# A change to a kernel

A Trainium2 kernel in Tile. Each change is traced through the code before it is run; then its result is given, and at the end why.

## The inputs

From the reference program:

~~~python
D_MODEL = 1024
BATCH = 1
SEQ = 256
DEPTH = 2
N_MIXERS = 4
GROUP_WIDTH = D_MODEL // N_MIXERS
HEADS = 4
HEAD_DIM = GROUP_WIDTH // HEADS
CONV_WIDTH = 3
SGU_CHUNK = 128
GLA_KEY_DIM = HEAD_DIM // 2
GLA_GATE_RANK = 16
GLA_GATE_NORMALIZER = 16.0
LA_CHUNK = 16
D_FF = 2816
N_EXPERTS = 8
TOP_K = 2
D_FF_EXPERT = 3584
N_MOD = 6
N_DENSE_LAYERS = (DEPTH + 1) // 2
N_MOE_LAYERS = DEPTH // 2
EPS = 1e-6
PROJ_SIZES = (
    GROUP_WIDTH, GROUP_WIDTH, GROUP_WIDTH,
    GROUP_WIDTH, GROUP_WIDTH,
    HEADS * GLA_KEY_DIM, HEADS * GLA_KEY_DIM, GROUP_WIDTH,
    GLA_GATE_RANK, GROUP_WIDTH,
    GROUP_WIDTH, GROUP_WIDTH, GROUP_WIDTH, GROUP_WIDTH,
)
IN_PROJ_WIDTH = sum(PROJ_SIZES)
N_EVEN = (DEPTH + 1) // 2
N_ODD = DEPTH // 2
RMS_EPS = 1e-6
GDN_HEADS = 4
GDN_DK = 128
GDN_DV = 128
GDN_QK_W = GDN_HEADS * GDN_DK
GDN_V_W = GDN_HEADS * GDN_DV
GDN_CONV = 4
GDN_CHUNK = 64
POOL_WINDOWS = (2, 4, 8, 16)
POOL_GROUPS = len(POOL_WINDOWS)
POOL_GROUP_W = 128
ATT_DH = 128
def setup_inputs(seed=0):
    out = dict(first_inputs(seed))
    for name, value in second_inputs(seed + 1).items():
        if name != "x":
            out[name + "_2"] = value
    return out
def setup_inputs(seed=0):
    import zlib
    import numpy as np
    out = dict(_drawn_inputs(seed))
    spreads = {}
    factors = {'norm_mix_g': 2.978,
     'norm_ffn_g': 3.814,
     'final_norm_g': 2.713,
     'sgu_norm_g': 8.0,
     'sgu_b': 8.0,
     'gla_b_gate': 6.918,
     'gla_norm_g': 8.0,
     'hgrn_lower_bounds': 5.284,
     'hgrn_norm_g': 8.0,
     'ada_b_2': 3.76,
     'norm_mix_2': 8.0,
     'norm_ffn_2': 6.972,
     'gdn_norm_2': 8.0,
     'pool_scale_2': 2.834,
     'att_q_norm_2': 8.0,
     'att_k_norm_2': 21.583,
     'ffn_conv_b_2': 26.535}
    for name, (base, spread) in spreads.items():
        noise = np.random.default_rng([zlib.crc32(name.encode()), seed]).standard_normal(out[name].shape)
        drawn = base * np.exp(spread * noise) if base else spread * noise
        out[name] = jnp.asarray(drawn.astype(out[name].dtype))
    for name, factor in factors.items():
        out[name] = (out[name] * factor).astype(out[name].dtype)
    return out
~~~

## The kernel

This version passes the check below. Parts that the changes do not touch are left out, as marked.

~~~python
from contextlib import ExitStack
import numpy as np
import concourse.bass as bass
import concourse.tile as tile
from concourse import mybir
F32 = mybir.dt.float32
F32R = mybir.dt.float32r
U32 = mybir.dt.uint32
AF = mybir.ActivationFunctionType
ALU = mybir.AluOpType
AX = mybir.AxisListType
PSUM = bass.MemoryType.PSUM
P = 128
T = 256
D = 1024
KD = D // P
DFF = 2816
EPS = 1e-6
FILL = [0, 3, 3, 0, 3, 3, 3, 0, 0]
RATE = [1.0, 0.85, 0.5, 0.0, 0.5, 0.5, 0.6, 0.0]
VEC = [True, False, True]
STATS = (29, 43, 57)
ATT = (4, 11, 19, 25, 31, 37)
ATT_LAST = (4, 9, 15, 21, 25, 31)
POOL_FIRST = [4, 5, 6, 7, 0, 1, 2, 3]
CONV_LAST = [4, 5, 6, 7, 2, 3, 0, 1]
def f32(ap):
    return ap.bitcast(F32)
class Net:
    def __init__(self, tc, ctx, A, off):
        self.at, self.block = {}, 0
        self.acc_tag = "acc"
        self.tc, self.nc, self.A, self.off = tc, tc.nc, A, off
        self.cp = ctx.enter_context(tc.tile_pool(name="cp", bufs=1))
        self.st = ctx.enter_context(tc.tile_pool(name="st", bufs=3))
        self.sm = ctx.enter_context(tc.tile_pool(name="smalls", bufs=2))
        self.pp = ctx.enter_context(tc.tile_pool(name="pp", bufs=2, space=PSUM))
        self.pos, self.early = {}, {}
        self.cst = {}
        self.ph, self.ph_name, self.ph_ops = None, "", []
        self.bgq, self.rate, self.credit, self.vector = [], 0.0, 0.0, False
    def c(self, name):
        g, o, w = self.off[name]
        return self.cst[g][:, o : o + w]
    def room_const(self, g, tag=None, pool=None):
        w = self.A[g].shape[1]
        self.cst[g] = (pool or self.cp).tile([P, w], F32, tag=tag or g, name=g, bufs=1)
    def load_const(self, g, tag=None, pool=None):
        self.room_const(g, tag, pool)
        self.nc.scalar.dma_start(self.cst[g], self.A[g])
    SETS = {"e": "natural_log_exp_and_others", "s": "silu_and_others", "g": "sigmoid_and_others"}
    def phase(self, name):
        if name == self.ph_name:
            return
        with ExitStack() as es:
            for o in self.ph_ops:
                es.enter_context(self.tc.issue_after(o.ins))
            self.ph = self.nc.scalar.preload_act_table_set(self.SETS[name])
        self.ph_name, self.ph_ops = name, []
    def act(self, out, in_, func, **kw):
        self.phase({AF.Exp: "e", AF.Ln: "e", AF.Silu: "s", AF.Sigmoid: "g"}[func])
        if self.ph is None:
            self.ph_ops.append(self.nc.scalar.activation(out, in_, func, **kw))
            return
        with self.tc.issue_after(self.ph.ins):
            self.ph_ops.append(self.nc.scalar.activation(out, in_, func, **kw))
    def raw(self, name, w=2048, tile=None):
        p = self.pos.get(name, 0)
        self.pos[name] = p + P * w
        t = self.st.tile([P, 2048], F32, tag="raw", name="raw", bufs=4) if tile is None else tile
        self.nc.sync.dma_start(t[:, :w], self.A[name][p : p + P * w].rearrange("(p w) -> p w", p=P))
        return t
    def split(self, hi, lo, src):
        self.nc.scalar.activation(hi, src, AF.Copy)
        self.nc.vector.tensor_sub(lo, src, f32(hi))
    def chunk(self, name, w=2048, half=1024, t=None):
        if self.early.get(name):
            return self.early[name].pop(0)
        t = self.raw(name, w) if t is None else t
        halves = []
        for o in range(0, w, half):
            n = min(half, w - o)
            hi = self.st.tile([P, 1024], F32R, tag="whi", name="whi", bufs=3)
            lo = self.st.tile([P, 1024], F32R, tag="wlo", name="wlo", bufs=3)
            self.split(hi[:, :n], lo[:, :n], t[:, o : o + n])
            halves.append((hi, lo))
        def at(c, n):
            hi, lo = halves[c // half]
            c %= half
            return hi[:, c : c + n], lo[:, c : c + n]
        return at
    def ahead(self, name, *widths):
        self.early[name] = [self.chunk(name, w) for w in widths]
    def psum(self, tag="mm", shape=(P, 2, 256), bufs=3):
        return self.pp.tile(list(shape), F32, tag=tag, name=tag, bufs=bufs)
    def small(self, shape=(P, 512)):
        return self.psum("x", shape, 4)
    def mm(self, out, lhsT, rhs, start=True, stop=True):
        self.nc.tensor.matmul(out, lhsT, rhs, start=start, stop=stop)
    def mm3(self, out, ahi, alo, bhi, blo, first, last):
        self.mm(out, ahi, bhi, first, False)
        self.mm(out, ahi, blo, False, False)
        self.mm(out, alo, bhi, False, last)
    def step(self):
        self.block += 1
        f = self.at.pop(self.block, None)
        if f:
            f()
    def dense(self, name, nm, rhs, evac, tail=False):
        rhi, rlo = rhs
        nk = rhi.shape[1]
        total, g, ps = nm * nk, 0, None
        while g < total:
            n = min(16, total - g)
            w = self.chunk(name, n * P)
# ... lines 116 to 137 left out
        at = [(m // 2, m % 2) for m in range(6)] + [(3, 0), (4, 0)]
# ... lines 139 to 157 left out
    def dense_tok(self, name, h, evac):
        w = self.chunk(name)
        ps = self.psum()
        for t in range(2):
            tk = slice(t * P, t * P + P)
            for k in range(KD):
                self.mm3(ps[:, t], h[0][:, k, tk], h[1][:, k, tk], *w(k * 256, 256), k == 0, k == KD - 1)
        evac(ps)
        self.background()
    def silu_c(self, name):
        t = self.sm.tile([P, KD], F32, tag="sc", name="sc")
        self.act(t, self.c(name), AF.Silu)
        cs = self.cp.tile([P, KD, 32], F32, name=f"cs_{name}")
        self.nc.gpsimd.memset(cs, 0.0)
        self.nc.gpsimd.tensor_copy(cs[:, :, 0], t)
        return cs
    def ada_job(self, wname, q, cs, bias):
        mod = self.cp.tile([P, 16], F32, name=f"mod_{wname}_{q}")
        self.bgq.append(dict(mod=mod, w=wname, cs=cs, bias=bias, k=0, ps=None, acc=None, begun=False))
        return mod
    def ada_chunk(self, vector):
# ... lines 179 to 182 left out
        if vector:
            fresh = j["acc"] is None
            if fresh:
                j["acc"] = self.wk.tile([P, 2048], F32, tag=self.acc_tag, name="acc", bufs=1)
# ... lines 187 to 194 left out
        if k == KD - 1:
            self.ada_flush(True)
            rows = self.sm.tile([P, 512], F32, tag="adar", name="adar", bufs=1)
# ... lines 198 to 205 left out
            self.bgq.pop(0)
    def ada_sum(self, j, lhsT, w, last):
        if not j["begun"]:
            j["ps"] = self.psum("ada", (P, 512), 1)
        for g in range(4):
            self.mm(j["ps"][32 * g : 32 * g + 32, :], lhsT, w[:, g * 512 : g * 512 + 512], not j["begun"], last)
        j["begun"] = True
    def ada_flush(self, last=False):
        j = self.bgq[0] if self.bgq else None
        if j and j["acc"] is not None:
            self.ada_sum(j, self.c("ones")[:, :32], j["acc"], last)
            j["acc"] = None
    def background(self, n=None, vector=None):
        self.credit += self.rate if n is None else n
        vector = self.vector if vector is None else vector
        while self.credit >= 1.0:
            self.credit -= 1.0
            if self.bgq:
                self.ada_chunk(vector)
    def need(self, mod):
        while any(j["mod"] is mod for j in self.bgq):
            self.background(1)
    def square(self, j):
        q = self.sm.tile([P, T], F32, tag="sq", name="sq", bufs=4)
        self.nc.scalar.activation(q, self.xT[:, j], AF.Square)
        if j in (0, 6, 7):
            self.sacc = [q] if j == 0 else self.sacc + [q]
        else:
            s = self.sm.tile([P, T], F32, tag="sacc", name="sacc")
            self.nc.vector.tensor_add(s, self.sacc[0], q)
            self.sacc = [s]
        return q
    def update(self, gate):
        def evac(m0, ps, n=2):
            for i in range(n):
                m = m0 + i
                self.nc.vector.scalar_tensor_tensor(
                    out=self.xT[:, m], in0=ps[:, i], scalar=gate[:, m : m + 1], in1=self.xT[:, m],
                    op0=ALU.mult, op1=ALU.add)
                self.square(m)
        return evac
    def rstd(self):
        ps = self.small()
        for i, s in enumerate(self.sacc):
            self.mm(ps[:, :T], self.c("ones"), s, i == 0, i == 2)
        r = self.sm.tile([P, T], F32, tag="rs", name="rs")
        self.act(r, ps[:, :T], AF.Ln, bias=self.epsc, scale=1.0 / D)
        self.act(r, r, AF.Exp, scale=-0.5)
        return r
    def gain(self, scale, g):
        a = self.sm.tile([P, KD], F32, tag="gain", name="gain")
        self.nc.vector.scalar_tensor_tensor(out=a, in0=scale, scalar=1.0, in1=g, op0=ALU.add, op1=ALU.mult)
        return a
    def square_between(self, j):
        if j == 0:
            self.gg = self.sm.tile([P, KD], F32, tag="gg", name="gg", bufs=1)
            self.nc.vector.tensor_mul(self.gg, self.c("fng"), self.c("fng"))
            self.nc.vector.tensor_scalar_add(self.gg, self.gg, EPS)
            self.pboth = self.small((P, T))
        q = self.square(j)
        self.mm(self.pboth, self.gg[:, j : j + 1].to_broadcast([P, P]), q, j == 0, j == KD - 1)
    def rstd_between(self):
        r = self.sm.tile([P, T], F32, tag="rs", name="rs")
        self.act(r, self.pboth, AF.Ln, bias=self.epsq, scale=1.0 / D)
        self.act(r, r, AF.Exp, scale=-0.5)
        return r
    def norm(self, a, b, r=None, fill=0):
# ... lines 273 to 275 left out
        hhi = self.cp.tile([P, KD, T], F32R, tag="hhi", name="hhi")
        hlo = self.cp.tile([P, KD, T], F32R, tag="hlo", name="hlo")
        for j in range(KD):
            bj = b[:, j : j + 1]
            t = self.sm.tile([P, T], F32, tag="ht", name="ht", bufs=3)
# ... lines 281 to 284 left out
    def lower_bounds(self):
        nc = self.nc
        a = self.c("hlb").rearrange("p (r b) -> p r b", r=2)
        m = self.sm.tile([P, 2], F32, name="lbm")
        nc.vector.tensor_max(m, a[:, 0], a[:, 1])
        e = self.sm.tile([P, 2, 2], F32, name="lbe")
# ... lines 291 to 297 left out
        lb = self.cp.tile([P, 2, 2], F32, name="lb")
        oml = self.cp.tile([P, 2, 2], F32, name="oml")
# ... lines 300 to 304 left out
    def tmp(self):
        return self.wk.tile([P, 2, T], F32, tag="tmp", name="tmp", bufs=4)
    def mix_a(self, L, h):
        nc, c, wk = self.nc, lambda n: self.c(f"{n}{L}"), self.wk
        W = f"w_in{L}"
        yhi = wk.tile([P, 8, T], F32R, name="yhi")
        ylo = wk.tile([P, 8, T], F32R, name="ylo")
        lq = wk.tile([P, 3, T], F32, name="lq")
        lk = wk.tile([P, 3, T], F32, name="lk")
        la = wk.tile([P, 3, T], F32, name="la")
# ... lines 315 to 318 left out
        ag = self.sm.tile([P, T], F32, tag="ht", name="ag", bufs=3)[:16]
# ... lines 320 to 324 left out
        ex = wk.tile([P, 3, T], F32, name="ex")
# ... lines 326 to 329 left out
        sr = wk.tile([P, 4, T], F32, name="sr")
        def ev_r(i):
            def ev(m0, ps):
                s = sr[:, 2 * i : 2 * i + 2]
                self.act(s, ps, AF.Sigmoid)
                nc.vector.tensor_mul(s, s, ps)
            return ev
        self.dense(W, 2, h, ev_r(0))
        self.dense(W, 2, h, ev_r(1))
        def ev_qk(m0, ps):
            nc.scalar.mul(lq[:, 0], ps[:, 0], 32.0 ** -0.5)
            nc.scalar.copy(lk[:, 0], ps[:, 1])
        self.dense(W, 2, h, ev_qk)
        self.dense(W, 2, h, lambda m0, ps: nc.scalar.copy(lq[:, 1:3], ps))
        vt = wk.tile([P, 2, 2, 256], F32, name="vt")
# ... lines 345 to 355 left out
        bb = wk.tile([P, 3, T], F32, name="bb")
# ... lines 357 to 359 left out
        half = lambda t: t.rearrange("p b (n j i) -> p (b n) j i", j=2, i=16)
        bc = lambda i: ch(bb)[:, :, i : i + 1].to_broadcast([P, 24, 32])
        hb_ = ch(bb)[:, :, 15:16].to_broadcast([P, 24, 16])
        eb = wk.tile([P, 3, T], F32, name="eb")
        ks = wk.tile([P, 3, T], F32, name="ks")
        qm0 = wk.tile([P, 2, 4, P], F32, name="qm0")
        qm1 = wk.tile([P, 2, 2, 2, P], F32, name="qm1")
        qx0 = wk.tile([P, 4, 8, 16], F32, name="qx0")
        qx1 = wk.tile([P, 2, 2, 8, 16], F32, name="qx1")
# ... lines 369 to 392 left out
        ke = wk.tile([P, 2, 3 * P], F32, name="ke")
# ... lines 394 to 398 left out
        S = wk.tile([P, 3, 8, 64], F32, name="S")
# ... lines 400 to 434 left out
        for vi in range(2):
            for hp in range(2):
# ... lines 437 to 448 left out
                sq = self.sm.tile([P, T], F32, tag="ht", name="osq", bufs=3)
# ... lines 450 to 452 left out
                rs = self.sm.tile([P, T], F32, tag="rs", name="ors")
                self.act(rs, pn, AF.Ln, bias=self.epsc)
                self.act(rs, rs, AF.Exp, scale=-0.5)
                yo = self.sm.tile([P, T], F32, tag="ht", name="oy", bufs=3)
# ... lines 457 to 463 left out
        def ev_v(ps):
            for t in range(2):
                st = self.sm.tile([P, 6], F32, name="bst")
                nc.vector.bn_stats(st, ps[:, t])
                mv = self.sm.tile([P, 2], F32, name="bmv")
                nc.vector.bn_aggr(mv, st)
                rs = self.sm.tile([P, 1], F32, name="brs")
                self.act(rs, mv[:, 1:2], AF.Ln, bias=self.epsc)
                self.act(rs, rs, AF.Exp, scale=-0.5)
                nc.vector.tensor_scalar(out=vn[:, t], in0=ps[:, t], scalar1=mv[:, 0:1], scalar2=rs, op0=ALU.subtract, op1=ALU.mult)
# ... lines 474 to 485 left out
        def ev_u(m0, ps):
            nc.vector.tensor_mul(ys, ys, ps)
            self.split(yhi[:, 2:4], ylo[:, 2:4], ys)
        self.dense(W, 2, h, ev_u)
        cc, yc = self.tmp(), self.tmp()
        cz = wk.tile([P, 2, T + 2], F32, name="cz")
        nc.gpsimd.memset(cz[:, :, 0:2], 0.0)
        self.dense(W, 2, h, lambda m0, ps: nc.scalar.copy(cc, ps))
        def ev_x(m0, ps):
            nc.vector.tensor_mul(cz[:, :, 2:], cc, ps)
            w = c("convw").rearrange("p (k b) -> p k b", b=2)
            for b in range(2):
                nc.vector.tensor_scalar_mul(yc[:, b], cz[:, b, 2:], w[:, 2, b : b + 1])
                for k in (1, 0):
                    nc.vector.scalar_tensor_tensor(out=yc[:, b], in0=cz[:, b, k : k + T], scalar=w[:, k, b : b + 1],
                                                   in1=yc[:, b], op0=ALU.mult, op1=ALU.add)
        self.dense(W, 2, h, ev_x)
        def ev_b(m0, ps):
            nc.vector.tensor_mul(yc, yc, ps)
            self.split(yhi[:, 0:2], ylo[:, 0:2], yc)
        self.dense(W, 2, h, ev_b)
        return yhi, ylo
    def ffn(self, h, name_up, name_dn, gate):
        nc = self.nc
        ghi = self.wk.tile([P, 22, T], F32R, name="ghi")
        glo = self.wk.tile([P, 22, T], F32R, name="glo")
        s = {}
        def ev(m0, ps):
            if m0 % 4 == 0:
                s[0] = self.wk.tile([P, 2, T], F32, tag="sil", name="sil", bufs=2)
                self.act(s[0], ps, AF.Silu)
            else:
                g = self.wk.tile([P, 2, T], F32, tag="gf", name="gf", bufs=2)
                nc.vector.tensor_mul(g, s[0], ps)
                i = (m0 // 4) * 2
                self.split(ghi[:, i : i + 2], glo[:, i : i + 2], g)
        self.dense(name_up, 44, h, ev)
        self.dense(name_dn, 8, (ghi, glo), self.update(gate), True)
    def split_router(self):
        self.rhi = self.cp.tile([P, 64], F32R, name="rhi")
        self.rlo = self.cp.tile([P, 64], F32R, name="rlo")
        self.split(self.rhi, self.rlo, self.c("router"))
    def route(self, h):
# ... lines 529 to 531 left out
        x = [wk.tile([P, 2, D], F32R, name=n, bufs=1) for n in ("xhi", "xlo")]
# ... lines 533 to 543 left out
        lt = self.sm.tile([P, T], F32, tag="ht", name="lt", bufs=3)[:8]
# ... lines 545 to 548 left out
        lg = wk.tile([P, 2, 8], F32, name="lg")
        nc.vector.tensor_copy(lg, pt[:, :16].rearrange("p (t e) -> p t e", t=2))
        mx = wk.tile([P, 2, 8], F32, name="mx")
        ix = wk.tile([P, 2, 8], U32, name="ix")
# ... lines 553 to 555 left out
        fx = wk.tile([P, 2, 8], F32, name="fx")
        nc.vector.tensor_copy(fx, ix)
        w2 = wk.tile([P, 2, 2], F32, name="w2")
# ... lines 559 to 563 left out
        oh = wk.tile([P, 2, 2, 8], F32, name="oh")
        sel = wk.tile([P, 2, 8], F32, name="sel")
        comb = wk.tile([P, 2, 8], F32, name="comb")
# ... lines 567 to 576 left out
        rm = wk.tile([P, 2, 8], F32, name="rm")
        cn = wk.tile([P, 2, 8], F32, name="cn")
        nc.vector.tensor_copy(cn, prv[:, 1])
        nc.vector.tensor_scalar_add(rm[:, 0], prv[:, 0, 0], 1.0)
        nc.vector.scalar_tensor_tensor(out=rm[:, 1], in0=prv[:, 0, 1], scalar=1.0, in1=cn[:, 0], op0=ALU.add, op1=ALU.add)
        nc.vector.tensor_mul(rm, rm, sel)
        nc.vector.tensor_scalar_add(rm, rm, -1.0)
        nc.vector.tensor_add(cn[:, 0], cn[:, 0], cn[:, 1])
        big = wk.tile([P, 1], F32, name="big")
        nc.vector.reduce_max(big, cn[:, 0], axis=AX.X)
        most = wk.tile([P, 1], mybir.dt.int32, name="most")
# ... lines 588 to 591 left out
        rmT = wk.tile([8, T], F32, name="rmT", bufs=1)
        nc.vector.tensor_copy(rmT, pt[:8, :T])
        return dict(comb=comb, rm=rm, rmT=rmT, most=most, xhi=xhi, xlo=xlo)
    def experts(self, R, gate, slot0, weights, done=None):
        nc, wk = self.nc, self.wk
        ns = slot0 // P
        E, later = {}, []
        flat = lambda t: t.rearrange("p a b -> p (a b)")
        def choose(e):
            oh = wk.tile([P, 2, 2, P], F32R, tag="oh2", name="oh2", bufs=2)
            for t in range(2):
                for i in range(2):
                    nc.vector.tensor_scalar(out=oh[:, t, i], in0=self.c("iota")[:, slot0 : slot0 + P],
                                            scalar1=R["rm"][:, t, e + i : e + i + 1], scalar2=None, op0=ALU.is_equal)
            E["oh"] = oh
            E["g"] = [wk.tile([P, KD, 2 * P], F32R, tag=n, name=n, bufs=1) for n in ("ghi", "glo")]
        def gather(j):
            ps = self.small((P, 2, 256))
            for i in range(2):
                w = slice((j + i) * P, (j + i) * P + P)
                for t in range(2):
                    self.mm(ps[:, i], R["xhi"][:, t, w], flat(E["oh"][:, t]), t == 0, False)
                    self.mm(ps[:, i], R["xlo"][:, t, w], flat(E["oh"][:, t]), False, t == 1)
            self.split(*(x[:, j : j + 2] for x in E["g"]), ps)
        def place(e):
            pb = self.small()
            self.mm(pb[:, :T], self.c("ident")[:8, e : e + 1].to_broadcast([8, P]), R["rmT"])
            put = wk.tile([P, T], F32R, tag="put", name="put", bufs=2)
            nc.vector.tensor_scalar(out=put, in0=pb[:, :T], scalar1=self.c("slot")[:, ns : ns + 1], scalar2=None, op0=ALU.is_equal)
            pw = self.small()
            for t in range(2):
                self.mm(pw[:, 0:1], f32(E["oh"][:, t, e % 2]), R["comb"][:, t, e : e + 1], t == 0, t == 1)
            wc = wk.tile([P, 1], F32, tag="wc", name="wc", bufs=2)
            nc.vector.tensor_copy(wc, pw[:, 0:1])
            E["put"], E["wc"] = put, wc
        def lead(e):
            if e % 2 == 0:
                later.append(lambda: choose(e))
                later.extend(lambda j=j: gather(j) for j in range(0, KD, 2))
            later.append(lambda: place(e))
        def scatter(yhi, ylo, put, m):
            ps = self.small((P, 2, 256))
            for i in range(2):
                w = slice((m + i) * P, (m + i) * P + P)
                self.mm(ps[:, i], yhi[:, w], put, True, False)
                self.mm(ps[:, i], ylo[:, w], put, False, True)
            for i in range(2):
                nc.vector.scalar_tensor_tensor(
                    out=self.xT[:, m + i], in0=ps[:, i], scalar=gate[:, m + i : m + i + 1], in1=self.xT[:, m + i],
                    op0=ALU.mult, op1=ALU.add)
        def run(n):
            for _ in range(min(n, len(later))):
                later.pop(0)()
        lead(0)
        run(len(later))
        for e in range(8):
            ghi, glo = E["g"]
            put, wc = E["put"], E["wc"]
            es = slice((e % 2) * P, (e % 2) * P + P)
            def up():
                ps = self.psum("mm", (P, 512))
                for q in range(2):
                    w = self.chunk("moe_up", t=next(weights))
                    for i in range(4):
                        k = q * 4 + i
                        self.mm3(ps, ghi[:, k, es], glo[:, k, es], *w(i * 512, 512), k == 0, k == KD - 1)
                    run(1)
                return ps
            acc = []
            def turn(s):
                pt = self.small((P, 4, P))
                for i in range(4):
                    nc.tensor.transpose(pt[:, i], s[:, i * P : i * P + P], self.c("ident"))
                thi = wk.tile([P, 4, P], F32R, tag="thi", name="thi", bufs=2)
                tlo = wk.tile([P, 4, P], F32R, tag="tlo", name="tlo", bufs=2)
                self.split(thi, tlo, pt)
                return thi, tlo
            def down(g, thi, tlo, s=None):
                if g == 0:
                    acc.extend(self.small() for _ in range(2))
                for q in range(2):
                    w = self.chunk("moe_dn", t=next(weights))
                    last = g == 6 and q == 1
                    for n, i in [(0, 0), (0, 1), (1, 0), (1, 1)] if last else [(0, 0), (1, 0), (0, 1), (1, 1)]:
                        k = q * 2 + i
                        self.mm3(acc[n], thi[:, k], tlo[:, k], *w(i * 1024 + n * 512, 512), g == 0 and k == 0, g == 6 and k == 3)
                    if s is not None and q == 0:
                        t = turn(s)
                    run(2)
                return None if s is None else (g + 1, *t)
            prev = None
            for g in range(7):
                pa, pb = up(), up()
                s = wk.tile([P, 512], F32, tag="sil", name="sil", bufs=2)
                self.act(s, pa, AF.Silu)
                nc.vector.tensor_mul(s, s, pb)
                if g == 6 and e < 7:
                    lead(e + 1)
                prev = down(*prev, s) if prev else (0, *turn(s))
            down(*prev)
            run(len(later))
            yhi = wk.tile([P, D], F32R, tag="yhi", name="yhi", bufs=1)
            ylo = wk.tile([P, D], F32R, tag="ylo", name="ylo", bufs=1)
            for n in range(2):
                w = slice(n * 512, n * 512 + 512)
                self.ph_ops.append(nc.scalar.activation(yhi[:, w], acc[n], AF.Copy, scale=wc))
                nc.vector.scalar_tensor_tensor(out=ylo[:, w], in0=acc[n], scalar=wc, in1=f32(yhi[:, w]), op0=ALU.mult, op1=ALU.subtract)
            later.extend(lambda m=m, a=(yhi, ylo, put): scatter(*a, m) for m in range(0, KD, 2))
        for m in range(0, KD + 2, 2):
            run(1)
            for i in range(2):
                if done and m:
                    done(m - 2 + i)
    def moe_weights(self, tiles):
        for n in ("moe_up", "moe_dn"):
            self.pos[n] = 0
        names = []
        for e in range(8):
            for g in range(7):
                names += ["moe_up"] * 4 + ["moe_dn"] * (2 if g else 0)
            names += ["moe_dn"] * 2
        q, ahead = [], (yield)
        while ahead is not None:
            if ahead < 0:
                p = self.pos[names[len(q) - 1]] - P * 2048
                self.nc.sync.dma_start(q[-1], self.A[names[len(q) - 1]][p : p + P * 2048].rearrange("(p w) -> p w", p=P))
            for _ in range(ahead):
                q.append(self.raw(names[len(q)], tile=tiles(len(q))))
            ahead = yield q[-1]
        for i in range(len(names)):
            if i >= len(q):
                q.append(self.raw(names[i], tile=tiles(i)))
            yield q[i]
    def moe_spare(self, tag):
        return self.cp.tile([P, 2048], F32, tag=tag, name="raw3")
    def moe_start(self):
        def tiles(i):
            i %= 11
            if i < 2:
                return self.pre.tile([P, 2048], F32, tag="pre", name="raw2")
            if i < 6:
                return self.st.tile([P, 2048], F32, tag="raw", name="raw", bufs=4)
            if i < 9:
                return self.wk.tile([P, 2048], F32, tag="raw2", name="raw2", bufs=3)
            return self.moe_spare("hlo" if i == 9 else "hhi")
        self.first = self.moe_weights(tiles)
        next(self.first)
        self.first.send(2)
    def moe(self, h, gate, done):
        first = self.first
        first.send(3)
        R = self.route(h)
        first.send(2)
        most = self.nc.values_load(R["most"][0:1, 0:1], min_val=0, max_val=T)
        pos = dict(self.pos)
        self.phase("s")
        self.ph, self.ph_ops = None, []
        with self.tc.If(most > self.cap):
            spare = first.send(0)
            more = self.moe_weights(lambda i: spare)
            next(more)
            self.experts(R, gate, P, more)
            self.pos = pos
            first.send(-1)
        self.pos, self.ph_ops = pos, []
        self.experts(R, gate, 0, first, done)
        self.ahead("ev_in", 64, 2048)
    def rms(self, sq, n, scale):
        pn = self.small()
        self.mm(pn[:, :n], self.c("ones"), sq)
        r = self.wk.tile([P, 512], F32, tag="rms", name="rms", bufs=1)
        self.act(r[:, :n], pn[:, :n], AF.Ln, bias=self.epsc, scale=scale)
        self.act(r[:, :n], r[:, :n], AF.Exp, scale=-0.5)
        return r[:, :n]
    def mix_even(self, h):
        nc, c, wk = self.nc, self.c, self.wk
        mm, ident = self.mm, self.c("ident")
        W = "ev_in"
        H = 4
        qkv = wk.tile([P, 12, T], F32, name="qkv")
        wcv = c("ecv").rearrange("p (k b) -> p k b", b=12)
        flat = lambda t: t.rearrange("p a b -> p (a b)")
        def ev_qkv(base):
            def ev(m0, ps):
                a = wk.tile([P, 2, T], F32, tag="cacc", name="cacc", bufs=2)
                for i in range(2):
                    b = base + m0 + i
                    nc.scalar.activation(a[:, i], ps[:, i], AF.Copy, scale=wcv[:, 3, b : b + 1])
                    for s in (1, 2, 3):
                        nc.vector.scalar_tensor_tensor(out=a[:, i, s:], in0=ps[:, i, : T - s], scalar=wcv[:, 3 - s, b : b + 1],
                                                       in1=a[:, i, s:], op0=ALU.mult, op1=ALU.add)
                self.act(qkv[:, base + m0 : base + m0 + 2], a, AF.Silu)
            return ev
# ... lines 785 to 788 left out
        ba = wk.tile([8, T], F32, tag="rms", name="ba")
# ... lines 790 to 794 left out
        be = wk.tile([P, 2, H], F32, name="be")
# ... lines 796 to 798 left out
        z = wk.tile([P, 2, H], F32, name="za")
        nc.vector.tensor_add(z, ptv[:, :, 4:8], c("dtb").unsqueeze(1).to_broadcast([P, 2, H]))
        za = wk.tile([P, 2, H], F32, name="zb")
# ... lines 802 to 805 left out
        ea = wk.tile([P, H], F32, name="ea")
        self.act(ea, c("alog"), AF.Exp)
        g = wk.tile([P, 2, H], F32, name="g")
# ... lines 809 to 813 left out
        gc = wk.tile([P, 2, H], F32, name="gc")
        nc.vector.tensor_copy(gc, pg[:, :8].rearrange("p (t h) -> p t h", t=2))
        kd = wk.tile([P, 2, H], F32, name="kd")
        nc.vector.tensor_sub(kd, pg[:, 8:16].rearrange("p (t h) -> p t h", t=2), gc)
        self.act(kd, kd, AF.Exp)
        bg = wk.tile([P, 2, H], F32, name="bg")
        self.act(bg, gc, AF.Exp)
        nc.vector.tensor_mul(bg, bg, be)
        dT = wk.tile([P, 2, H, P], F32, name="dT")
        eG = wk.tile([P, 2, H, P], F32, name="eG")
# ... lines 824 to 835 left out
        for b in range(0, 8, 2):
            o = flat(qkv[:, b : b + 2])
            sq = wk.tile([P, 2, T], F32, tag="m1", name="csq", bufs=2)
# ... lines 839 to 842 left out
        kbg = wk.tile([P, 2, H, P], F32, name="kbg")
        kdec = wk.tile([P, 2, H, P], F32, name="kdec")
        vb = wk.tile([P, 2, H, P], F32, name="vb")
        LT = wk.tile([P, 2, H, P], F32, name="LT")
        inT = dT
        Tm = wk.tile([P, 2, H, P], F32, name="Tm")
        Um = wk.tile([P, 2, H, P], F32, name="Um")
        bcs = lambda m: m.unsqueeze(1).to_broadcast([P, H, P])
        for t in range(2):
# ... lines 852 to 861 left out
            kb = wk.tile([P, H, P], F32, tag="m1", name="kb", bufs=2)
# ... lines 863 to 867 left out
            lb = wk.tile([P, H, P], F32, tag="lb", name="lb", bufs=2)
# ... lines 869 to 878 left out
        for lv in range(1, 6):
            for t in range(2):
                lb = wk.tile([P, H, P], F32, tag="lb", name="lb", bufs=2)
# ... lines 882 to 885 left out
                m1 = wk.tile([P, H, P], F32, tag="m1", name="m1", bufs=2)
# ... lines 887 to 900 left out
        yhi = wk.tile([P, 8, T], F32R, tag="yhi", name="yhi", bufs=1)
        ylo = wk.tile([P, 8, T], F32R, name="ylo")
        zs = wk.tile([P, H, T], F32, name="zs")
        self.dense(W, 4, h, lambda m0, ps: self.act(zs[:, m0 : m0 + 2], ps, AF.Silu))
        PD = 16
        px = wk.tile([P, H, PD + T], F32, name="px")
        pa = wk.tile([P, H, PD + T], F32, name="pa")
# ... lines 908 to 911 left out
        pb = wk.tile([P, 3, PD + T], F32, name="pb")
# ... lines 913 to 918 left out
        for gi, x in enumerate(pooled):
            hd = wk.tile([P, PD], F32, tag="phd", name="phd", bufs=2)
# ... lines 921 to 924 left out
        for gi in range(0, 4, 2):
# ... lines 926 to 928 left out
            pl = wk.tile([P, 2, T], F32, tag="cacc", name="pl", bufs=2)
# ... lines 930 to 949 left out
        S = wk.tile([P, H, P], F32, tag="lb", name="S", bufs=2)
# ... lines 951 to 978 left out
        for b in range(0, 4, 2):
            sq = wk.tile([P, 2, T], F32, tag="m1", name="csq", bufs=2)
# ... lines 981 to 987 left out
    def mix_odd(self, h):
        nc, c, wk, mm = self.nc, self.c, self.wk, self.mm
        yhi = wk.tile([P, 8, T], F32R, name="yhi")
        ylo = wk.tile([P, 8, T], F32R, name="ylo")
        gqk = wk.tile([P, 1], F32, name="gqk")
        nc.vector.scalar_tensor_tensor(out=gqk, in0=c("aqn"), scalar=128.0 ** -0.5, in1=c("akn"), op0=ALU.mult, op1=ALU.mult)
        flat = lambda t: t.rearrange("p a b -> p (a b)")
        self.ones_r = wk.tile([P, P], F32R, name="onesr")
        nc.scalar.activation(self.ones_r, c("ones"), AF.Copy)
        def head(hd):
            q = wk.tile([P, 3, T], F32, tag="q", name="q", bufs=2)
            k = wk.tile([P, 3, T], F32, tag="k", name="k", bufs=2)
            v = wk.tile([P, 2, 3 * P], F32, tag="v", name="v", bufs=2)
            slope = 2.0 ** -(hd + 1)
            sqs, pos, S, pTs = {}, {}, {}, {}
            def ev(m0, ps):
                gi = m0 // 2
                sq = wk.tile([P, 2, T], F32, tag="sq", name="sq", bufs=2)
                nc.scalar.activation(sq, ps, AF.Square)
                sqs[gi] = [wk.tile([P, 2, T], F32R, tag=f"sq{i}", name="sq", bufs=2) for i in range(2)]
                self.split(*sqs[gi], sq)
                pos[gi] = ps
            def scale(gi):
                pr = self.small()
                for i in range(2):
                    mm(pr, self.ones_r, flat(sqs[gi][i]), i == 0, i == 1)
                r = wk.tile([P, 2, T], F32, tag="rms", name="rms", bufs=2)
                self.act(flat(r), pr, AF.Ln, bias=self.epsc, scale=1.0 / 128.0)
                self.act(r, r, AF.Exp, scale=-0.5)
                nc.vector.tensor_mul(q[:, gi], pos[gi][:, 0], r[:, 0])
                nc.vector.scalar_tensor_tensor(out=k[:, gi], in0=pos[gi][:, 1], scalar=gqk, in1=r[:, 1], op0=ALU.mult, op1=ALU.mult)
            def scores(t):
                n = 128 * (t + 1)
                s = S[t] = wk.tile([P, 3 * n], F32, tag=f"s{t}", name="s", bufs=2)
# ... lines 1022 to 1030 left out
                m = wk.tile([P, 1], F32, tag="m", name="m", bufs=2)
                nc.vector.tensor_reduce(out=m, in_=s, axis=AX.X, op=ALU.max, negate=True)
                l = wk.tile([P, 1], F32, tag="l", name="l", bufs=2)
# ... lines 1034 to 1036 left out
            def transposed(t):
                nb = 3 * (t + 1)
                pTs[t] = wk.tile([P, nb, P], F32, tag=f"pT{t}", name="pT", bufs=2)
                for b0 in range(0, nb, 4):
                    b1 = min(nb, b0 + 4)
                    pt = self.small((P, 4, P))
                    for b in range(b0, b1):
                        nc.tensor.transpose(pt[:, b - b0], S[t][:, b * P : b * P + P], c("ident"))
                    nc.vector.tensor_copy(pTs[t][:, b0:b1], pt[:, : b1 - b0])
            def outputs(t):
                nb = 3 * (t + 1)
                po = self.small((P, P))
                for b in range(nb):
                    gi, st = divmod(b, t + 1)
                    mm(po, v[:, st, gi * P : gi * P + P], pTs[t][:, b], b == 0, b == nb - 1)
                o = wk.tile([P, P], F32, tag="o", name="o", bufs=2)
                nc.scalar.copy(o, po)
                tk = slice(t * P, t * P + P)
                self.split(yhi[:, hd, tk], ylo[:, hd, tk], o)
# ... lines 1056 to 1077 left out
        self.at, self.block = then, 0
        return yhi, ylo
    def ffn2(self, h, L, gate):
        nc, wk, c = self.nc, self.wk, self.c
        ghi = wk.tile([P, 22, T], F32R, name="ghi")
        glo = wk.tile([P, 22, T], F32R, name="glo")
        cw = c(f"fcw{L}").rearrange("p (k b) -> p k b", b=22)
        s = {}
        def ev(m0, ps):
            j = (m0 // 4) * 2
            if m0 % 4 == 0:
                s[0] = wk.tile([P, 2, T], F32, tag="sil", name="sil", bufs=2)
# ... lines 1090 to 1097 left out
            else:
                g = wk.tile([P, 2, T], F32, tag="gf", name="gf", bufs=2)
# ... lines 1100 to 1104 left out
    def start(self):
        nc = self.nc
        self.load_const("k0")
        self.xT = self.cp.tile([P, KD, T], F32, name="xT")
# ... lines 1109 to 1112 left out
        self.epsc = self.cp.tile([P, 1], F32, name="epsc")
        nc.vector.memset(self.epsc, EPS)
        self.epsq = self.cp.tile([P, 1], F32, name="epsq")
        nc.vector.memset(self.epsq, EPS * EPS)
        self.onec = self.cp.tile([P, 1], F32, name="onec")
# ... lines 1118 to 1120 left out
    def load_rest(self):
        for g in ("k1", "l0", "s0"):
            self.nc.sync.dma_start(self.cst[g], self.A[g])
    def jobs(self):
        self.jobs = [[self.ada_job(f"w_ada{L}", q, self.cs1, self.c(f"bada{L}")[:, q * 16 : q * 16 + 16]) for q in range(3)]
                     for L in range(2)]
        self.jobs += [[self.ada_job(f"w_ada_2{L}", q, self.cs2, self.c(f"bada_2{L}")[:, q * 16 : q * 16 + 16]) for q in range(3)]
                      for L in range(2)]
    def first_block(self, ctx, stop=99):
# ... lines 1130 to 1133 left out
        for L in range(2):
            if L == 1:
                self.pre = ctx.enter_context(tc.tile_pool(name="pre", bufs=2))
# ... lines 1137 to 1143 left out
            with ExitStack() as es:
                self.wk = es.enter_context(tc.tile_pool(name=f"wk_m{L}", bufs=1))
                if L == 0:
                    self.lower_bounds()
                self.sc = self.wk.tile([P, 2, 2, 4, P], F32, name="sc")
                nc.gpsimd.memset(self.sc, 0.0)
                self.vector = L == 0 and VEC[0]
                y = self.mix_a(L, h)
                if stop == 10 + L:
                    return self.dump(y)
                self.vector = L == 0 and VEC[1]
                self.need(m1)
                if L == 1:
# ... lines 1157 to 1160 left out
                self.ada_flush()
                self.vector = False
                if L == 0:
                    self.ahead("ffn_up", 2048)
            self.need(m2)
            if L == 1:
                self.first.send(4)
            if stop == 20 + L:
                return self.dumpx()
            with ExitStack() as es:
                self.wk = es.enter_context(tc.tile_pool(name=f"wk_f{L}", bufs=1))
                h = self.norm(self.gain(m2[:, 0:8], c(f"nffn{L}")), m1[:, 8:16], fill=FILL[2 * L + 1])
                if L == 0:
                    self.load_const("l1", "layer")
                    self.rate, self.vector = RATE[1], True
                    self.ffn(h, "ffn_up", "ffn_dn", m2[:, 8:16])
                    self.ahead("w_in1", P, 2048)
                    self.ada_flush()
                    self.vector = False
                else:
                    self.rate = 0.0
# ... lines 1182 to 1184 left out
    def second_block(self, stop=99):
        tc, nc, c = self.tc, self.nc, self.c
        for L in range(2):
# ... lines 1188 to 1202 left out
            with ExitStack() as es:
                self.wk = es.enter_context(tc.tile_pool(name=f"wk_s{L}", bufs=1))
# ... lines 1205 to 1219 left out
            with ExitStack() as es:
                self.wk = es.enter_context(tc.tile_pool(name=f"wk_g{L}", bufs=1))
# ... lines 1222 to 1230 left out
        self.nc.sync.dma_start(self.A["out"], self.xT)
    def run(self, stop=99, only=None):
        self.start()
        if only != 2:
            with ExitStack() as ctx:
                self.first_block(ctx, stop)
            if stop in (10, 20, 30, 11, 21, 31):
                return
        else:
            del self.bgq[:6]
            self.load_rest()
            for j in range(KD):
                self.square_between(j)
        self.second_block(stop)
    def dump(self, pair):
        o = self.cp.tile([P, 8, T], F32, name="dbg")
        self.nc.vector.tensor_add(o, f32(pair[0]), f32(pair[1]))
        self.nc.sync.dma_start(self.A["out"], o)
    def dumpx(self):
        self.nc.sync.dma_start(self.A["out"], self.xT)
def _blocks(w):
    k, n = w.shape
    return w.reshape(k // P, P, n // P, P).transpose(2, 0, 1, 3)
def _chunks(b):
    return [b[i : i + 16].transpose(1, 0, 2).ravel() for i in range(0, len(b), 16)]
def _pairs(w):
    b = _blocks(w)
    m, k = b.shape[:2]
    return b.reshape(m // 2, 2, k, P, P).transpose(0, 2, 1, 3, 4).reshape(-1, P, P)
def _fm(w):
    return _chunks(_pairs(w))
def _late(w, order=range(8)):
    b = _blocks(w)[:, list(order)]
    first = b[:, :4].transpose(1, 0, 2, 3).reshape(-1, P, P)
    rest = b[:6, 4:].reshape(3, 2, 4, P, P).transpose(0, 2, 1, 3, 4).reshape(-1, P, P)
    return _chunks(np.concatenate([first, rest, b[6:, 4:].reshape(-1, P, P)]))
def _tail(w):
    return _chunks(np.concatenate([_pairs(w[:, : -2 * P]), _blocks(w)[-2:].reshape(-1, P, P)]))
def _updown(a, b):
    a, b = (_pairs(w).reshape(11, 16, P, P) for w in (a, b))
    return np.concatenate(_chunks(np.stack([a, b], 1).reshape(-1, P, P)))
def _tm(w):
    k, n = w.shape
    return [w.reshape(k // P, P, n).transpose(1, 0, 2).ravel()]
def _cols(v):
    return v.reshape(-1, P).T
def pack(inp):
    i = {k: np.asarray(v) for k, v in inp.items()}
    A, groups, off = {}, {}, {}
    def put(g, name, arr):
        a = np.ascontiguousarray(arr, dtype=np.float32)
        at = sum(x.shape[1] for x in groups.setdefault(g, []))
        groups[g].append(a)
        off[name] = (g, at, a.shape[1])
# ... lines 1285 to 1297 left out
    put("k1", "mscan", np.tile((np.arange(T) % 32 != 0), (P, 1)))
    put("l1", "router", i["moe_router"][0].reshape(KD, P, 8).transpose(1, 0, 2).reshape(P, 64))
    put("l1", "iota", np.tile(np.arange(T), (P, 1)))
    put("l1", "sutri", ar[:, None] < ar[None])
    put("l1", "slot", np.stack([ar, ar + P], 1))
    for L in range(2):
# ... lines 1304 to 1311 left out
        put(l, f"og{L}", np.stack([np.tile(i["gla_norm_g"][L], 2), np.tile(i["hgrn_norm_g"][L], 2)], 1))
# ... lines 1313 to 1326 left out
    put("s0", "alog", np.tile(i["gdn_a_log_2"][0], (P, 1)))
    put("m0", "dtb", np.tile(i["gdn_dt_bias_2"][0], (P, 1)))
    put("m0", "gdn", _cols(i["gdn_norm_2"][0]))
    same = ar[:, None] // 64 == ar[None] // 64
# ... lines 1331 to 1336 left out
    put("m0", "pinv", np.tile((np.float32(1) / cnt).reshape(1, -1), (P, 1)))
# ... lines 1338 to 1346 left out
        A[g] = np.concatenate(arrs, 1)
# ... lines 1348 to 1378 left out
def kernel(**inputs):
# ... lines 1380 to 1383 left out
    A, feed = {}, {}
    for name, a in arrays.items():
        feed[f"in_{name}_dram"] = a
        A[name] = nc.dram_tensor(f"in_{name}_dram", a.shape, mybir.dt.from_np(a.dtype), kind="ExternalInput").ap()
    A["out"] = nc.dram_tensor("out_0_dram", (P, KD, T), F32, kind="ExternalOutput").ap()
# ... lines 1389 to 1395 left out
~~~

## The check

Each version is built for the chip and then run in the instruction-level simulator with its race detector on. The run must end, and the outputs must be finite and agree with the reference within bounds. A version can fail by a data race, a semaphore race, a deadlock, NaN or inf, wrong values, a read of memory that it has not written, or a refusal by the build. The simulator fills memory that was never written with NaN and refuses most reads of bytes that still belong to an earlier tile. Tile gives a tile its slot at its first write; tiles of one tag take their slots in the order in which the code first writes them, while other ready work may be reordered; a deadlock over slots is found when the kernel is built.

## Change 1, to the kernel above

~~~diff
--- before.py
+++ after.py
@@ -26,10 +26,32 @@
 CONV_LAST = [4, 5, 6, 7, 2, 3, 0, 1]
 def f32(ap):
     return ap.bitcast(F32)
+class Stream:
+    def __init__(self, net, tiles):
+        self.net, self.tiles, self.i, self.t = net, tiles, 0, []
+        names = []
+        for e in range(8):
+            for g in range(7):
+                names += ["moe_up"] * 4 + ["moe_dn"] * (2 if g else 0)
+            names += ["moe_dn"] * 2
+        self.names = names
+    def read(self, i):
+        name = self.names[i]
+        p = self.names[:i].count(name) * P * 2048
+        self.net.nc.sync.dma_start(self.t[i], self.net.A[name][p : p + P * 2048].rearrange("(p w) -> p w", p=P))
+    def load(self, n):
+        for _ in range(n):
+            self.t.append(self.tiles(len(self.t)))
+            self.read(len(self.t) - 1)
+    def take(self):
+        if self.i == len(self.t):
+            self.load(1)
+        self.i += 1
+        return self.t[self.i - 1]
 class Net:
     def __init__(self, tc, ctx, A, off):
         self.at, self.block = {}, 0
-        self.acc_tag = "acc"
+        self.acc_tag, self.frugal = "acc", False
         self.tc, self.nc, self.A, self.off = tc, tc.nc, A, off
         self.cp = ctx.enter_context(tc.tile_pool(name="cp", bufs=1))
         self.st = ctx.enter_context(tc.tile_pool(name="st", bufs=3))
@@ -73,18 +95,23 @@
     def split(self, hi, lo, src):
         self.nc.scalar.activation(hi, src, AF.Copy)
         self.nc.vector.tensor_sub(lo, src, f32(hi))
-    def chunk(self, name, w=2048, half=1024, t=None):
+    def chunk(self, name, w=2048, half=1024, src=None):
         if self.early.get(name):
             return self.early[name].pop(0)
-        t = self.raw(name, w) if t is None else t
+        t = src() if src else self.raw(name, w)
         halves = []
-        for o in range(0, w, half):
+        def add():
+            o = len(halves) * half
             n = min(half, w - o)
             hi = self.st.tile([P, 1024], F32R, tag="whi", name="whi", bufs=3)
             lo = self.st.tile([P, 1024], F32R, tag="wlo", name="wlo", bufs=3)
             self.split(hi[:, :n], lo[:, :n], t[:, o : o + n])
             halves.append((hi, lo))
+        while len(halves) * half < w and not self.frugal:
+            add()
         def at(c, n):
+            while len(halves) <= c // half:
+                add()
             hi, lo = halves[c // half]
             c %= half
             return hi[:, c : c + n], lo[:, c : c + n]
@@ -595,7 +622,7 @@
     def experts(self, R, gate, slot0, weights, done=None):
         nc, wk = self.nc, self.wk
         ns = slot0 // P
-        E, later = {}, []
+        E, later = dict(wc=None), []
         flat = lambda t: t.rearrange("p a b -> p (a b)")
         def choose(e):
             oh = wk.tile([P, 2, 2, P], F32R, tag="oh2", name="oh2", bufs=2)
@@ -643,19 +670,18 @@
             for _ in range(min(n, len(later))):
                 later.pop(0)()
         lead(0)
-        run(len(later))
+        run(3)
         for e in range(8):
             ghi, glo = E["g"]
-            put, wc = E["put"], E["wc"]
             es = slice((e % 2) * P, (e % 2) * P + P)
             def up():
                 ps = self.psum("mm", (P, 512))
                 for q in range(2):
-                    w = self.chunk("moe_up", t=next(weights))
+                    w = self.chunk("moe_up", src=weights.take)
                     for i in range(4):
                         k = q * 4 + i
                         self.mm3(ps, ghi[:, k, es], glo[:, k, es], *w(i * 512, 512), k == 0, k == KD - 1)
-                    run(1)
+                    run(1 if E["wc"] else 3)
                 return ps
             acc = []
             def turn(s):
@@ -670,8 +696,8 @@
                 if g == 0:
                     acc.extend(self.small() for _ in range(2))
                 for q in range(2):
-                    w = self.chunk("moe_dn", t=next(weights))
-                    last = g == 6 and q == 1
+                    w = self.chunk("moe_dn", src=weights.take)
+                    last = g == 6 and q == 1 and not self.frugal
                     for n, i in [(0, 0), (0, 1), (1, 0), (1, 1)] if last else [(0, 0), (1, 0), (0, 1), (1, 1)]:
                         k = q * 2 + i
                         self.mm3(acc[n], thi[:, k], tlo[:, k], *w(i * 1024 + n * 512, 512), g == 0 and k == 0, g == 6 and k == 3)
@@ -685,8 +711,10 @@
                 s = wk.tile([P, 512], F32, tag="sil", name="sil", bufs=2)
                 self.act(s, pa, AF.Silu)
                 nc.vector.tensor_mul(s, s, pb)
-                if g == 6 and e < 7:
-                    lead(e + 1)
+                if g == 6:
+                    put, wc = E["put"], E["wc"]
+                    if e < 7:
+                        lead(e + 1)
                 prev = down(*prev, s) if prev else (0, *turn(s))
             down(*prev)
             run(len(later))
@@ -702,26 +730,6 @@
             for i in range(2):
                 if done and m:
                     done(m - 2 + i)
-    def moe_weights(self, tiles):
-        for n in ("moe_up", "moe_dn"):
-            self.pos[n] = 0
-        names = []
-        for e in range(8):
-            for g in range(7):
-                names += ["moe_up"] * 4 + ["moe_dn"] * (2 if g else 0)
-            names += ["moe_dn"] * 2
-        q, ahead = [], (yield)
-        while ahead is not None:
-            if ahead < 0:
-                p = self.pos[names[len(q) - 1]] - P * 2048
-                self.nc.sync.dma_start(q[-1], self.A[names[len(q) - 1]][p : p + P * 2048].rearrange("(p w) -> p w", p=P))
-            for _ in range(ahead):
-                q.append(self.raw(names[len(q)], tile=tiles(len(q))))
-            ahead = yield q[-1]
-        for i in range(len(names)):
-            if i >= len(q):
-                q.append(self.raw(names[i], tile=tiles(i)))
-            yield q[i]
     def moe_spare(self, tag):
         return self.cp.tile([P, 2048], F32, tag=tag, name="raw3")
     def moe_start(self):
@@ -734,26 +742,24 @@
             if i < 9:
                 return self.wk.tile([P, 2048], F32, tag="raw2", name="raw2", bufs=3)
             return self.moe_spare("hlo" if i == 9 else "hhi")
-        self.first = self.moe_weights(tiles)
-        next(self.first)
-        self.first.send(2)
+        self.first = Stream(self, tiles)
+        self.first.load(2)
     def moe(self, h, gate, done):
         first = self.first
-        first.send(3)
+        first.load(3)
         R = self.route(h)
-        first.send(2)
+        first.load(2)
         most = self.nc.values_load(R["most"][0:1, 0:1], min_val=0, max_val=T)
-        pos = dict(self.pos)
+        up0 = self.chunk("moe_up", src=first.take)
         self.phase("s")
         self.ph, self.ph_ops = None, []
         with self.tc.If(most > self.cap):
-            spare = first.send(0)
-            more = self.moe_weights(lambda i: spare)
-            next(more)
-            self.experts(R, gate, P, more)
-            self.pos = pos
-            first.send(-1)
-        self.pos, self.ph_ops = pos, []
+            spare, self.frugal = first.t[-1], True
+            self.experts(R, gate, P, Stream(self, lambda i: spare))
+            first.read(len(first.t) - 1)
+            self.frugal = False
+        self.ph_ops = []
+        self.early["moe_up"] = [up0]
         self.experts(R, gate, 0, first, done)
         self.ahead("ev_in", 64, 2048)
     def rms(self, sq, n, scale):
@@ -1164,7 +1170,7 @@
                     self.ahead("ffn_up", 2048)
             self.need(m2)
             if L == 1:
-                self.first.send(4)
+                self.first.load(4)
             if stop == 20 + L:
                 return self.dumpx()
             with ExitStack() as es:
~~~

### Trace

1. Hunks in order.
- `Stream`: replaces the generator; writes tiles `self.t[i]` by SP DMA from `moe_up`/`moe_dn` at offset `names[:i].count(name) * P * 2048`.
- `__init__`: adds `self.frugal`.
- `chunk`: `src` callable; in frugal mode the `whi`/`wlo` halves (bufs=3 each) are made at first use.
- `experts` head: `E["wc"]` starts None; `run(3)`; `put, wc` no longer read at the top.
- `up`: `weights.take`; `run(1 if E["wc"] else 3)`.
- `down`: `weights.take`; `last` order off when frugal.
- `g == 6`: `put, wc` captured before `lead(e + 1)`.
- `moe_weights` removed; `moe_start` and `first_block` call `load`.
- `moe`: `up0` split before the If (two `whi`, two `wlo` slots), handed over in `self.early`; the If body runs frugal on `spare`.

2. Are the stream offsets and preloads kept? Loads are 2 + 4 + 3 + 2 = 11 tiles, indices 0..10, as before, matching `i %= 11`. Per expert `names` holds 4, then 6 × 6, then 2: 42 entries. Index 0..3 give up offsets 0..3, index 8 gives dn offset 0, index 10 gives up offset 8. These equal the old running `self.pos`. `up0` takes index 0; the main pass pops it from `self.early` without calling `src`, so the next `take` returns index 1. `self.early["moe_up"] = [up0]` is set after the If, so the If body does not pop it. The removed generator carried no waits of its own. The indexing is unchanged.

3. Is `spare` restored? `spare = first.t[-1]` is tile 10, tag `hhi`. The inner `Stream` writes it at each `take`, and `first.read(10)` reloads up offset 8 at the end of the body. If the branch is skipped, the original load stands. The value is right in both cases.

4. Do `whi`/`wlo` slots suffice inside the If? `up0` holds 2 of 3 slots of each tag, with readers only after the If. One slot is left. In frugal `up`, `w(i * 512, 512)` has c = 0, 512, 1024, 1536, so half 0 is used by i = 0, 1 and half 1 is added at i = 2; half 0 has no later reader. In frugal `down` the order is (0,0), (1,0), (0,1), (1,1), c = 0, 512, 1024, 1536, monotone. The `last` order (c = 0, 1024, 512, 1536) would need both halves, and `not self.frugal` turns it off. Each `add` waits only on matmuls already written. The next `take` overwrites `spare` after both splits of the previous chunk are traced, since half 1 is added before the chunk ends. One slot is enough on the printed lines.

5. Is splitting `up0` before the If blocked? The earlier users of `whi`/`wlo` have their matmuls before this point, and tile 0 (`pre`) was loaded in `moe_start`. Whether `route` takes chunks lies in left-out lines; its readers would precede this line in any case. No cycle shows.

6. Does the delayed `lead(0)` keep gathers ahead of their readers? `later` = choose, gather(0), gather(2), gather(4), gather(6), place(0). `run(3)` runs choose, gather(0), gather(2), so `E["g"]` exists and blocks 0..3 are written. First `up`, q = 0 reads k = 0..3. Then `E["wc"]` is None, so `run(3)` runs gather(4), gather(6), place(0). q = 1 reads k = 4..7, now written. The reads follow their writes.

7. PSUM during that stretch. `ps` of tag `mm` is an open group in its own tile; gathers and `place` use tag `x` (bufs=4), with `acc` not yet allocated (it comes at `down` g == 0). At most `pb` and `pw` and gather tiles rotate, each released after its evacuation. No shortage and no shared bank.

8. Are `put, wc` captured for the right expert? For e = 0, place(0) ran in step 6; at g == 6 `E` still holds expert 0's pair, since `lead(1)` only queues after the capture. place(e + 1) runs in the following `down` calls or `run(len(later))`, so at e + 1, g == 6, `E` holds its pair; the same for e = 7. Both tags have bufs=2, and the old tiles were live over the same span. The values match.

9. What does `E["wc"]` hold at `run(1 if E["wc"] else 3)` after the first call? `place` ends with `E["put"], E["wc"] = put, wc`, where `wc` is the tile from `wk.tile([P, 1], F32, tag="wc", ...)`. At e = 0, g = 0, q = 0 the test is on None. At q = 1 it is a truth test on the tile object itself. The passing code never tests a tile this way in the printed lines: it writes `j["acc"] is None`, `j["acc"] is not None`, `t is None`; `if prev` tests a tuple, `if j` a dict. A plain Python object is truthy; one with a length is truthy at 128 rows; one that defines its own truth test could raise at build time. The Trainium skill does not say. The printed lines give no evidence of a refusal. If truthy, `run(1)` applies from then on as before. This remains an open risk of a build failure, not a finding.

10. Stream slots in the main pass. Index 11 asks for a `pre` slot; tile 0 is released after the `up0` split, tile 1 after its split. Index 21 asks for tag `hhi` once `spare` is released, after the main pass splits index 10. `up0` half 0 frees after i = 0, 1 and half 1 after i = 2, 3; index 1 needs the free third slot plus the one from half 0, both available from earlier matmuls. The rotation matches the old one, with no circular wait.

11. Engine neighbours and space. The two new Copy activations precede `self.phase("s")`; the Trainium skill page "ScalarE: Activation LUTs" states that copy sits in every table set, and `split` does not join `ph_ops`. No tag, shape or bufs count grows, so no space sum is needed. No operand changes engine or memory.

12. Weighing. Offsets, restore of `spare`, gather order and the `put, wc` capture all hold. The riskiest new access is the single free `whi`/`wlo` slot inside the If while `up0` holds two across it; it is closed by lazy `add()` and `last = g == 6 and q == 1 and not self.frugal`. Residual risks are a slot deadlock from how Tile allocates around an If, and the truth test on the tile in step 9; neither follows from the printed lines. The forecast is a pass.

Verdict before the run: it passes the check (chance of passing: 66 in 100).

### Result

The version deadlocked.

~~~text
DeadlockException: Deadlock detected!
Tile raw_14487 (needed by I-14488, InstDMACopy from kernel.py::41) is waiting for a slot of tag 'raw' (without tag= or offset=, a tile's tag is its name) of pool 'st' (bufs=4); all of that tag's slots are held by raw_5518, raw_5520, raw_5522, raw_5524.
Tile raw2_14465 (needed by I-14466, InstDMACopy from kernel.py::41) is waiting for a slot of tag 'pre' of pool 'pre' (bufs=2); all of that tag's slots are held by raw2_14442, raw2_5240.
Tile raw2_14588 (needed by I-14589, InstDMACopy from kernel.py::41) is waiting for a slot of tag 'raw2' (without tag= or offset=, a tile's tag is its name) of pool 'wk_f1' (bufs=3); all of that tag's slots are held by raw2_5572, raw2_5574, raw2_5576.
Tile raw3_14658 (needed by I-14659, InstDMACopy from kernel.py::41) is waiting for a slot of tag 'hlo' of pool 'cp' (bufs=1); all of that tag's slots are held by raw3_5706.
Tile raw3_14689 (needed by I-14690, InstDMACopy from kernel.py::41) is waiting for a slot of tag 'hhi' of pool 'cp' (bufs=1); all of that tag's slots are held by raw3_5708.
Tile whi_5765 (needed by I-5733, BassTileConditionalBlock from kernel.py::756) is waiting for a slot of tag 'whi' (without tag= or offset=, a tile's tag is its name) of pool 'st' (bufs=3); only 2 of that tag's slots are held (by whi_5724, whi_5728), but this control-flow block can't start until as many are free as its body uses.
If the tiles on a line above must be live at the same time, raise bufs= for their tag or give some of them another tag.
  line 1395, in kernel: with tile.TileContext(nc) as tc:
~~~

## Trying a fix

The whi line names BassTileConditionalBlock I-5733, the If. It may start only when as many whi slots are free as its body uses. Two of three are held by whi_5724 and whi_5728, the halves of `up0 = self.chunk("moe_up", src=first.take)`, read only after the If. One is free, yet the body needs more: lazy `add()` limits live halves, not the block's likely demand for the rotating tag. wlo has the same slip. The raw, pre, raw2, hlo and hhi lines are later stream loads stuck behind the If. The repair must leave whi and wlo out of the body while `up0` stays early. The body's own yhi and ylo slots have the same shape and dtype, and are free between experts once the scatters are issued.

~~~diff
--- before.py
+++ after.py
@@ -104,6 +104,6 @@
             o = len(halves) * half
             n = min(half, w - o)
-            hi = self.st.tile([P, 1024], F32R, tag="whi", name="whi", bufs=3)
-            lo = self.st.tile([P, 1024], F32R, tag="wlo", name="wlo", bufs=3)
+            pool, tags, bufs = (self.wk, ("yhi", "ylo"), 1) if self.frugal else (self.st, ("whi", "wlo"), 3)
+            hi, lo = (pool.tile([P, 1024], F32R, tag=n, name=n, bufs=bufs) for n in tags)
             self.split(hi[:, :n], lo[:, :n], t[:, o : o + n])
             halves.append((hi, lo))
@@ -726,4 +726,6 @@
                 nc.vector.scalar_tensor_tensor(out=ylo[:, w], in0=acc[n], scalar=wc, in1=f32(yhi[:, w]), op0=ALU.mult, op1=ALU.subtract)
             later.extend(lambda m=m, a=(yhi, ylo, put): scatter(*a, m) for m in range(0, KD, 2))
+            if self.frugal:
+                run(len(later))
         for m in range(0, KD + 2, 2):
             run(1)
~~~

The body no longer asks for whi or wlo, so `up0` can hold two slots of each across it. The frugal halves use yhi and ylo with one slot: each half's last matmul precedes the next `add()`, and the four scatters are issued before the next expert's first half. No tag grows, so no space is added. The remaining risk is another tag that the block waits for, hidden by this line. A pass is likely. Chance of passing: 85 in 100.

The patched version passed the check.

The run confirms that the block starts once its body takes no `whi` or `wlo`; the patched version was not run on a chip. The patch cures the fault for the check. It gives up overlap in the body: one slot per half, scatters not spread over the next expert. "read only after the If" is inexact: `tensor_sub` in `split` reads `hi` before it. "must leave" is too strong as a general rule: given room in SBUF for four more halves, `up0` could take its own tags.

## Why change 1 failed

The rule comes from the message: a conditional block starts only when, for each tag whose held tiles its body does not use, as many slots are free as its whole body uses, so frugal use inside does not help if that count is higher than what is free. Tiles whose last readers can run only after the block, as here, cannot be released to it. The kernel before the change was protected because no printed line split a chunk before `tc.If` for matmuls behind it. The build stops, so nothing reaches a chip.

On a chip. The build stops while the instructions are being ordered, so no program exists and nothing reaches a chip.

The trace in hindsight. Step 4 visited the right place and counted correctly (two held, one left), then closed with "One slot is enough on the printed lines." It assumed that a block may be entered with one free slot if its halves are live one at a time, and no printed line supported that. Its own count, with the readers of `up0` behind `self.early["moe_up"] = [up0]`, showed that any higher entry demand could never be met.

Step 5's "No cycle shows" looked only at earlier users of the tags, not at the block that waits for them. Step 10 covered only the main pass. Step 12 named a slot deadlock around an If as a residual risk, yet called the single free slot closed by lazy `add()`. The patched version keeps `up0` across the If and passes, so the early split was sound once the body drew on other tags. The truth test of step 9 did not stop the build.

To carry over. When a change leaves tiles of a tag live across a `tc.If` whose body allocates the same tag, compare the slots free at block entry with what the whole body uses, not with a one-at-a-time rotation. If the free slots fall short and the holders are not used in the body and have readers that can run only behind the block, forecast a build-time deadlock.
